# A change to a kernel

A Trainium2 kernel in raw Bass. Each change is traced through the code before it is run; then its result is given, and at the end why.

## The inputs

From the reference program:

~~~python
D_MODEL = 1024
BATCH = 1
SEQ = 1024
DEPTH = 1
DEC_BATCH = 1
DEC_SEQ = 64
PAST_LEN = 2048
CHUNK = 64
NH_A = 4
D_A = 1024
DH_A = D_A // NH_A
D_B = 1024
CONV_W = 31
D_FF = 2816
FFN_CONV_W = 3
EPS = 1e-6
SPLITS = [D_A, 2 * D_A, 3 * D_A, 4 * D_A, 4 * D_A + NH_A, 4 * D_A + 2 * NH_A, 4 * D_A + 2 * NH_A + 2 * D_B]
N_IN = 4 * D_A + 2 * NH_A + 2 * D_B + 2 * D_MODEL
kernel_name = 'mlstm_conformer_hybrid_stream'
_drawn_inputs = setup_inputs
def setup_inputs(seed: int = 0) -> dict:
    key = jax.random.key(seed)
    ks = jax.random.split(key, 32)
    nrm = jax.random.normal
    f32 = jnp.float32
    def gain(k, shape):
        return 1.0 + 0.05 * nrm(k, shape, f32)
    return {
        'x_prompt': nrm(ks[0], (BATCH, SEQ, D_MODEL), f32),
        'x_sample': nrm(ks[1], (DEC_BATCH, DEC_SEQ, D_MODEL), f32),
        'state_mlstm_C': 0.05 * nrm(ks[2], (DEPTH, DEC_BATCH, NH_A, DH_A, DH_A), f32),
        'state_mlstm_n': 0.1 * nrm(ks[3], (DEPTH, DEC_BATCH, NH_A, DH_A), f32),
        'state_mlstm_m': jax.random.uniform(ks[4], (DEPTH, DEC_BATCH, NH_A), f32, 0.0, 2.0),
        'cache_conv': 0.5 * nrm(ks[5], (DEPTH, DEC_BATCH, CONV_W - 1, D_B), f32),
        'cache_ffn_conv': nrm(ks[6], (DEPTH, DEC_BATCH, FFN_CONV_W - 1, 2 * D_FF), f32),
        'norm_mix_pre': gain(ks[7], (DEPTH, D_MODEL)),
        'norm_mix_post': gain(ks[8], (DEPTH, D_MODEL)),
        'norm_ffn_pre': gain(ks[9], (DEPTH, D_MODEL)),
        'norm_ffn_post': gain(ks[10], (DEPTH, D_MODEL)),
        'w_in': nrm(ks[11], (DEPTH, D_MODEL, N_IN), f32) * D_MODEL ** -0.5,
        'b_i': 0.1 * nrm(ks[12], (DEPTH, NH_A), f32),
        'b_f': jnp.linspace(3.0, 6.0, NH_A, dtype=f32)[None, :] + 0.1 * nrm(ks[13], (DEPTH, NH_A), f32),
        'mlstm_norm': gain(ks[14], (DEPTH, D_A)),
        'w_proj_a': nrm(ks[15], (DEPTH, D_A, D_MODEL), f32) * D_A ** -0.5,
        'conv_dw': nrm(ks[16], (DEPTH, CONV_W, D_B), f32) * CONV_W ** -0.5,
        'conv_b': 0.02 * nrm(ks[17], (DEPTH, D_B), f32),
        'conv_ln_g': gain(ks[18], (DEPTH, D_B)),
        'conv_ln_b': 0.02 * nrm(ks[19], (DEPTH, D_B), f32),
        'w_proj_b': nrm(ks[20], (DEPTH, D_B, D_MODEL), f32) * D_B ** -0.5,
        'b_proj_b': 0.02 * nrm(ks[21], (DEPTH, D_MODEL), f32),
        'b_merge': 0.1 * nrm(ks[22], (DEPTH, 2 * D_MODEL), f32),
        'w_out': nrm(ks[23], (DEPTH, D_MODEL, D_MODEL), f32) * D_MODEL ** -0.5,
        'w_up': nrm(ks[24], (DEPTH, D_MODEL, 2 * D_FF), f32) * D_MODEL ** -0.5,
        'ffn_dw': nrm(ks[25], (DEPTH, FFN_CONV_W, 2 * D_FF), f32) * FFN_CONV_W ** -0.5,
        'ffn_dw_b': 0.02 * nrm(ks[26], (DEPTH, 2 * D_FF), f32),
        'w_down': nrm(ks[27], (DEPTH, D_FF, D_MODEL), f32) * D_FF ** -0.5,
    }
def setup_inputs(seed=0):
    import zlib
    import numpy as np
    out = dict(_drawn_inputs(seed))
    spreads = {}
    factors = {'conv_ln_b': 4.615, 'ffn_dw_b': 3.501}
    for name, (base, spread) in spreads.items():
        noise = np.random.default_rng([zlib.crc32(name.encode()), seed]).standard_normal(out[name].shape)
        drawn = base * np.exp(spread * noise) if base else spread * noise
        out[name] = __import__('jax').numpy.asarray(drawn.astype(out[name].dtype))
    for name, factor in factors.items():
        out[name] = (out[name] * factor).astype(out[name].dtype)
    return out
~~~

## The kernel

This version passes the check below. Parts that the changes do not touch are left out, as marked.

~~~python
from contextlib import ExitStack
import concourse.bass as bass
from concourse import mybir
F32 = mybir.dt.float32
F32R = mybir.dt.float32r
ALU = mybir.AluOpType
ACT = mybir.ActivationFunctionType
P = 128
D = 1024
KB = D // P
SEQ, DEC = 1024, 64
S0 = SEQ
T = S0 + DEC
NC = 3
# ... lines 15 to 17 left out
NCHUNK = SEQ // L
NSTEP = NCHUNK + 1
# ... lines 20 to 22 left out
CE = (CW + 1) // 2
CO = CW // 2
NOP = 1 + CE + CO + CE + 3
# ... lines 26 to 34 left out
PV = {n: KB * j for j, n in enumerate(("pre", "post", "fpre", "fpost", "mnorm", "convb", "lng", "lnb",
# ... lines 36 to 39 left out
PHALF = {n: KB * j for j, n in enumerate(("lng", "lnb", "bga", "bgb"))}
def wd(c):
    return min(CH, T - c * CH)
def cut(c, at=0):
# ... lines 44 to 58 left out
XN = 4
XW = T // XN
WSLOTS = [(t, c) for c in range(XN) for t in START] + [(t, c) for t in IN_TILES[3:] for c in range(NC)]
N_A = 5
S_B = 3 * XN + 3 * (N_A - 3)
PAIRS_B = [("u", 2), ("k", 1), ("v", 1), ("u", 3), ("q", 1), ("k", 2), ("u", 4), ("v", 2), ("q", 2), ("u", 5), ("k", 3),
           ("v", 3), ("g", 0), ("u", 6), ("q", 3), ("g", 1), ("u", 7), ("g", 2), ("g", 3)]
NB = len(PAIRS_B)
# ... lines 67 to 81 left out
def b_at(i, prod, u):
    return S_B + 14 * i + order_b(i).index((prod, u)) + 1
def done(s):
    return s + 1 + (14 * NB if s >= S_B else 0)
# ... lines 86 to 88 left out
    on_ring = [prod for prod in POS if aslot(NB - 1, prod) in ((2 * n + 2) % 6, (2 * n + 3) % 6)]
    return max(b_at(NB - 1, prod, 1) for prod in on_ring) if on_ring else b_at(NB - 2, 3, 1)
def a_at(i, prod):
    return N_A + len(HI_ORDER) * i + HI_ORDER.index(prod) + 1
def hi_of(n):
# ... lines 94 to 101 stand in the diff
        slots.append(at)
        if r in SUM_AFTER:
            name, c = SUM_AFTER[r]
            slots.append(((name, 0), c))
    return slots
SLOTS = in_slots()
NS = len(SLOTS)
ND = NS + 14 * NB
SLOT = {(kind, k, c): s for s, ((kind, k), c) in enumerate(SLOTS)}
def last_slot(kind, k):
    return SLOT[kind, k, (XN if (kind, k) in START else NC) - 1]
# ... lines 113 to 119 left out
def is_last(s):
    t, c = SLOTS[s]
    return c == (XN if t in START else NC) - 1
STEPS = [(h, j) for h in range(NH) for j in range(NSTEP)]
FULL = [s for s, (t, c) in enumerate(SLOTS) if t[0] not in ("mu", "var")]
NTH_FULL = {s: r for r, s in enumerate(FULL)}
STEP_AT = [S_B + 22 + i for i in range(len(STEPS))]
STEP_IN = {at: i for i, at in enumerate(STEP_AT)}
STEPS_END = FULL[STEP_AT[-1] + 3]
def step_at(s, after):
    if s not in NTH_FULL:
        return None
    return STEP_IN.get(NTH_FULL[s] - after)
def rows_before(i):
    return sum(at + 3 < STEP_AT[i] for at in STEP_AT)
def scores_before(i):
# ... lines 136 to 145 stand in the diff
        e = NOP * k
        after_pair = [t for t in TAPS_AT if t >= e]
        slot = [r for r, t in enumerate(TAPS_SLOT) if t >= e]
        ahead = (after_pair[0] if after_pair else TAPS_SLOT[slot[0] + 2]) - e
    ops = [("d", i) for i in range(CO)]
    first = ops[:max(ahead - 1, 0)]
    assert ahead - 1 <= CO
    left = ops[len(first):]
    mixed = []
    for i in range(CE):
        mixed += [("a", i), ("e", i)]
        while left and len(left) * CE > (CE - 1 - i) * (CO - len(first)):
            mixed.append(left.pop(0))
# ... lines 159 to 165 stand in the diff
LO0 = N_IN - N_BY_DVE
AB_IN = [64 * len(range(p, NB, 2)) for p in range(2)]
ACC_IN = [16 * sum(1 for i in range(N_BY_DVE, n + 1) if i % 2 == n % 2) for n in range(N_IN)]
N_GATE = IN_TILES.index(("gate", 0))
GATE_END = SLOT["gate", 0, NC - 1]
def taps_of(t0, t1):
    while t0 < t1:
        k, j = divmod(t0, NOP)
        n = min(NOP - j, t1 - t0)
        yield k, j, j + n
        t0 += n
def taps_at(s):
    r = s - S_B
    return list(taps_of(TAPS_SLOT[r], TAPS_SLOT[r + 1])) if 0 <= r < len(TAPS_SLOT) - 1 else []
def convs_by(t0, t1):
# ... lines 181 to 193 stand in the diff
N_WO = 3
PB0, PA0, WO0 = N_IN, N_IN + KB, N_IN + 2 * KB
N_RING = WO0 + N_WO
W_B = WO0 + KB + 2 * FB
# ... lines 198 to 203 left out
def pcut(p, at=0):
# ... lines 205 to 211 left out
for j_, t_, p_ in PLAIN:
    plains += 2 if p_ == 3 else 1
    PLAIN_EVAC.append(plains)
# ... lines 215 to 220 left out
def pair_end(j):
    if j < N_PLAIN:
        return N_UP + max(q for q, at in enumerate(PLAIN) if at[0] == j) + 1
# ... lines 224 to 239 left out
def batch_of(b):
    return max(i for i, first in enumerate(G_BATCH) if first <= b)
# ... lines 242 to 246 left out
for s_, ((kind_, k_), c_) in enumerate(SLOTS):
    evacs += 4 if kind_ == "gate" else 2 if kind_ == "ua" and is_last(s_) else 1
    EVAC_AT.append(evacs)
def build(nc, x, wts, wdn, par, gate_par, c_in, conv_halo, ffn_halo, y_out, c_out, m_out,
# ... lines 251 to 269 left out
    class Room:
        def __init__(self, at):
            self.at = at
        def __call__(self, name, shape, dt=F32):
# ... lines 274 to 278 left out
            assert self.at <= 229368, (name, self.at)
# ... lines 280 to 283 left out
    fz = Room(at_rz)("fz", [P, 2 * KB, T])
    room = Room(at_w)
    fraw, flo, fhi = [], [], []
    for s in range(3):
        flo.append(Room(room.at)(f"flo{s}", [P, 1024], F32R))
        fraw.append(room(f"fraw{s}", [P, 1024]))
# ... lines 290 to 301 left out
    room.at = max(room.at, at_dead + 8 * XP[0][1])
    decs = room("decs", [P, NH, 16])
    halfs = room("halfs", [P, KB * len(PHALF)])
# ... lines 305 to 416 left out
    for at in (at_rz, at_rz + 8 * blk, at_s, at_s + 4 * blk, at_rz + 4 * blk, at_rz + 12 * blk):
# ... lines 418 to 424 left out
    with ExitStack() as ctx:
# ... lines 426 to 450 left out
        grp_done = sem("grp_done")
# ... lines 452 to 476 left out
        s_full = sem("s_full")
        kv_copied = sem("kv_copied")
        w_neg = sem("w_neg")
        w_exp = sem("w_exp")
        a_set = sem("a_set")
        nq_full = sem("nq_full")
# ... lines 483 to 500 left out
        nt_set = sem("nt_set")
        nth = sem("nth")
# ... lines 503 to 557 left out
        def _(sp):
# ... lines 559 to 625 left out
            def load_head(h):
# ... lines 627 to 632 left out
                else:
                    sp.wait_ge(qk_in, 96 * (h - 1))
                    sp.wait_ge(nq_full, NSTEP * (h - 1))
                for b in range(6):
                    sp.dma_start(qkv[h % 2][:, b, :], scr_qkv[h - 1, b]).then_inc(qk_in, 16)
            def pairs():
                for i, (kind, k) in enumerate(PAIRS_B):
                    was_v1 = i and PAIRS_B[i - 1][0] != "u"
                    nxt = i + 1 < NB
                    if nxt:
                        if i:
                            sp.wait_ge(grp_done, b_at(i - 1, 7, 1))
                        else:
                            sp.wait_ge(grp_done, done(S_B - 1 - NC))
# ... lines 647 to 667 left out
                    for j in range(KB):
                        if STORE_PAIR.get(j) == i - 1 and j + 2 < KB:
                            load_u(j + 2)
                    for j in range(KB):
                        if STORE_PAIR.get(j) == i:
                            store_conv(j)
                sp.wait_ge(grp_done, ring_free(N_A + 2))
                weights(N_A + 2)
            def load_nb(i):
                h, j = STEPS[i]
                sp.dma_start(nb[i % 2][:, :], scr_neg[h][step_cols(j)].partition_broadcast(P)).then_inc(nb_in[i % 2], 16)
# ... lines 679 to 684 stand in the diff
                        weights(tile + 3)
                    tile += 1
                if s == 3 * XN - 1:
                    sp.wait_ge(grp_done, done(s))
# ... lines 689 to 699 left out
                if s == GATE_END + 12:
# ... lines 701 to 703 left out
                    load_nb(0), load_nb(1)
# ... lines 705 to 709 left out
                if s == S_B + 2:
                    store_v1(NB - 1)
                    for j in range(KB):
                        if STORE_PAIR.get(j) == NB - 1 and j + 2 < KB:
                            load_u(j + 2)
                if s == S_B + 4:
# ... lines 716 to 728 left out
                if s == S_B:
                    pairs()
                i = step_at(s, 2)
                if i is not None and STEPS[i][1] == NCHUNK - 1:
                    sp.wait_ge(cupd, 2 * i + 2)
                    sp.dma_start(c_out[0][:, STEPS[i][0]], cb[0][:, :, :]).then_inc(cp_out, 16)
                i = step_at(s, 4)
                if i is not None:
                    h, j = STEPS[i]
# ... lines 738 to 747 left out
                i = step_at(s, 2)
                if s == GATE_END + 18:
                    load_head(1)
                if i is not None and STEPS[i][1] == NSTEP - 1 and STEPS[i][0] < 2:
                    load_head(STEPS[i][0] + 2)
# ... lines 753 to 773 stand in the diff
                        sp.wait_ge(z_out[j], 16 * len(STEPS) // 2)
                    sp.wait_ge(cp_out, 16 * NH)
                    sp.wait_ge(cd_out, 16 * NH)
                    sp.wait_ge(grp_done, done(s - 1))
                    sp.wait_ge(v1_out, 16 * V1_STORES[NB])
# ... lines 779 to 798 left out
            for m in range(KB):
                sp.dma_start(fz[:, KB + m, :], scr_ga[m]).then_inc(gate_in[m], 16)
# ... lines 801 to 904 left out
        def _(pool):
# ... lines 906 to 941 left out
            for s in range(NS):
# ... lines 943 to 947 left out
                if is_last(s) and SLOTS[s][0][0] not in ("mu", "var"):
# ... lines 949 to 951 left out
                    if N_BY_DVE <= tile + 2 < N_IN:
                        pool.wait_ge(grp_done, done(s))
# ... lines 954 to 960 left out
        def _(pe):
# ... lines 962 to 972 left out
            def first_product(b):
                hi, lo = fhi[0], flo[0]
# ... lines 975 to 1013 left out
            def scores(i):
# ... lines 1015 to 1033 left out
                mm.then_inc(s_full, 1)
            def values(i):
# ... lines 1036 to 1049 left out
                pe.matmul(bank(4, 0, VW), wt[p][:, :], vt[p][:, :], start=True, stop=True).then_inc(nq_full, 1)
# ... lines 1051 to 1080 left out
            def pairs():
                pe.wait_ge(x_log, XN)
                for i in range(NB):
                    for prod, u in order_b(i):
                        w = XP[2 * u][1]
                        e = 2 * i + u + 1
                        if prod in (1, 6, 7, 4):
# ... lines 1088 to 1094 left out
                            elif i == 0:
                                pe.wait_ge(t_free, EVAC_AT[S_B - 2 + u])
# ... lines 1097 to 1182 left out
            pe.wait_ge(zs_set, 2 * len(STEPS))
            pe.wait_ge(hn_set, len(STEPS))
# ... lines 1185 to 1217 left out
            for i, (m, p) in enumerate(WO_ORDER):
# ... lines 1219 to 1222 left out
                if m < N_WO:
                    hi, lo = fhi[(WO0 + m) % 3], flo[(WO0 + m) % 3]
                    if m not in seen:
                        pe.wait_ge(w_lo, OPS + WO0 + m + 1 - LO0)
                else:
                    hi, lo = xhi[m - N_WO], xlo[m - N_WO]
# ... lines 1229 to 1358 left out
        def _(act):
# ... lines 1360 to 1362 left out
            def minus(n):
                act.wait_ge(w_cast, 16 * (n + 1 - N_BY_DVE))
                act.activation(flo[n % 3][:, :], fhi[n % 3][:, :].bitcast(F32), ACT.Copy, scale=-1.0).then_inc(w_hi, 1)
# ... lines 1366 to 1375 left out
            def x_root(c):
                act.wait_ge(x_ms, c + 1)
                act.activation(rst[c][:, :], bank(2 + c, 0, XW), ACT.Ln, bias=eps[:, 0:1], scale=1.0 / D).then_inc(x_log, 1)
                act.wait_ge(x_log, c + 1)
                act.activation(rst[c][:, :], rst[c][:, :], ACT.Exp, scale=-0.5).then_inc(x_r, 1)
# ... lines 1381 to 1392 left out
            def scores(i):
# ... lines 1394 to 1401 left out
                act.wait_ge(w_neg, i + 1)
                act.activation(wt[p][:, :], wt[p][:, :], ACT.Exp).then_inc(w_exp, 1)
            def values(i):
                h, j = STEPS[i]
                p = i % 2
                if j:
                    act.wait_ge(nq_full, i + 1)
# ... lines 1409 to 1416 left out
            def rows_out(i):
# ... lines 1418 to 1422 left out
                for b in range(2):
                    act.activation(zs[p][:, b, :], bank(3, 256 + b * L, L), ACT.Copy,
                                   scale=mnq[:, 2 * h + b:2 * h + b + 1]).then_inc(zs_set, 1)
            def evac(s, kind, k, c):
                b = bank(s % 2, 0, width(s))
                act.wait_ge(grp_done, done(s))
                here = cols_of(s)
                if kind == "ua":
# ... lines 1431 to 1434 left out
                    if is_last(s):
                        act.activation(g[:, GS0:GW], b[:, n1:n1 + DEC], ACT.Copy, scale=0.5).then_inc(t_free, 1)
                elif kind == "ub":
                    if c == 0 and k:
                        act.wait_ge(glu_set, 2 * k)
                    if (kind, k) not in START:
                        act.activation(spl[0][:, here], b, ACT.Tanh, scale=0.5).then_inc(t_free, 1)
                    else:
                        act.activation(spl[0][:, here], b, ACT.Copy).then_inc(t_free, 1)
                elif kind == "gate":
                    if c == 0:
                        act.wait_ge(const_set, 15)
                    act.activation(r_i[0:NH, cut(c)], b[0:NH, :], ACT.Identity, bias=gpar[:, 0:1]).then_inc(t_free, 1)
# ... lines 1448 to 1451 left out
                elif kind in ("q", "k", "v"):
                    h = k // 2
                    at = 2 * "kvq".index(kind) + k % 2
                    act.activation(qkv[h % 2][:, at, cut(c)], b, ACT.Copy, scale=DH ** -0.5 if kind == "k" else 1.0)\
                        .then_inc(t_free, 1)
                elif kind in ("ga", "gb", "o"):
# ... lines 1458 to 1463 left out
                    bias = 0.0
                    if kind != "o":
                        at = PHALF["b" + kind] + k
                        bias = halfs[:, at:at + 1]
                    act.activation(spl[i % 2][:, cut(c)], b, ACT.Tanh, bias=bias, scale=0.5).then_inc(t_free, 1)
                    if kind == "gb" and c == NC - 1:
                        act.wait_ge(t_free, EVAC_AT[s])
                        act.activation(spl[i % 2][:, :], spl[i % 2][:, :], ACT.Copy, bias=0.5, scale=0.5).then_inc(spl_set, 1)
                elif kind == "mu":
                    act.activation(stat[:, cut(c)], b, ACT.Copy, scale=1.0 / P).then_inc(t_free, 1)
                else:
                    if c == 0:
                        act.wait_ge(xc_set, KB + 4)
                    act.activation(stat[:, cut(c)], b, ACT.Copy, scale=1.0 / D).then_inc(t_free, 1)
# ... lines 1478 to 1483 left out
            def a_minus(i, prod):
# ... lines 1485 to 1487 left out
                act.activation(alo[s][:, :], ahi[s][:, :].bitcast(F32), ACT.Copy, scale=-1.0).then_inc(w_hi, 1)
            def part_whole(u, which):
# ... lines 1490 to 1497 left out
                elif which == 1:
                    act.wait_ge(grp_done, done(S_B - 1))
# ... lines 1500 to 1504 left out
            def first_of(i):
                kind, k = PAIRS_B[i]
                if kind == "g":
                    act.wait_ge(c11_set, 2 * i + 2)
                    act.wait_ge(c12_set, 2 * i + 2)
                    at = PHALF["bga"] + k
                    act.activation(v0[i % 2][:, :], v0[i % 2][:, :], ACT.Tanh, bias=halfs[:, at:at + 1], scale=0.5).then_inc(spl_set, 1)
                elif kind == "k":
                    act.wait_ge(c11_set, 2 * i + 2)
                    act.wait_ge(c12_set, 2 * i + 2)
                    act.activation(v0[i % 2][:, :], v0[i % 2][:, :], ACT.Copy, scale=DH ** -0.5).then_inc(spl_set, 1)
            def second_of(i):
# ... lines 1517 to 1521 left out
                if kind == "k":
                    act.activation(v1[:, :], v1[:, :], ACT.Copy, scale=DH ** -0.5).then_inc(spl_set, 1)
                    return
                at = PHALF["bgb"] + k
                bias = halfs[:, at:at + 1] if kind == "g" else 0.0
                act.activation(v1[:, :], v1[:, :], ACT.Tanh, bias=bias, scale=0.5).then_inc(spl_set, 1)
                act.wait_ge(spl_set, SPL_AT[i] + 1)
                act.activation(v1[:, :], v1[:, :], ACT.Copy, bias=0.5, scale=0.5).then_inc(spl_set, 1)
# ... lines 1530 to 1536 left out
            def piece(i, prod, u):
                b = bank(2 * (i % 2) + u, 0, XP[2 * u][1])
                act.wait_ge(grp_done, b_at(i, prod, u))
                dst = v0[i % 2] if prod in (1, 6) else v1
                p = 2 * u + (prod in (6, 7))
                act.activation(dst[:, pcut(p)], b, ACT.Copy).then_inc({1: p1_set, 6: u2_set, 7: u3_set, 4: c21_set}[prod], 1)
            def pairs():
                part_whole(0, 1), part_whole(1, 1)
                for i in range(NB):
                    if V0_STORES[i % 2][i]:
                        act.wait_ge(spl_out[i % 2], 16 * V0_STORES[i % 2][i])
                    piece(i, 1, 0), piece(i, 1, 1)
                    if i == 0:
# ... lines 1550 to 1558 stand in the diff
                        act.wait_ge(glu_set, 4 + U_BEFORE[i])
                    piece(i, 7, 0)
                    if i + 1 < NB:
                        a_hi(i + 1, 1)
                    piece(i, 7, 1)
# ... lines 1564 to 1567 left out
                    piece(i, 4, 0), piece(i, 4, 1)
# ... lines 1569 to 1571 left out
                    for j in range(KB):
                        if STORE_PAIR.get(j) == i:
# ... lines 1574 to 1579 left out
            for s, ((kind, k), c) in enumerate(SLOTS):
                if s == S_B:
                    pairs()
                if s == S_B + 2:
# ... lines 1584 to 1592 left out
                i = step_at(s, 0)
                if i is not None:
                    scores(i)
                if s == MEAN_AT:
                    act.wait_ge(csq_set, KB)
                    act.activation(cacc[:, :], csum[:, :], ACT.Square, scale=KB ** -0.5).then_inc(csq_sq, 1)
                if s == DEV_AT:
# ... lines 1600 to 1612 left out
                if is_last(s) and kind not in ("mu", "var"):
# ... lines 1614 to 1626 left out
                if (kind, k) == START[1] and is_last(s):
                    act.wait_ge(t_free, EVAC_AT[s])
                    act.activation(spl[0][:, :], spl[0][:, :], ACT.Tanh, scale=0.5).then_inc(spl_set, 1)
                if s == SLOT["gate", 0, NC - 1] + 2:
# ... lines 1631 to 1633 left out
                    act.activation(r_t[0:NH, :], r_t[0:NH, :], ACT.Exp, scale=-1.0).then_inc(gate_act, 1)
                if s == SLOT["gate", 0, NC - 1] + 3:
                    act.wait_ge(gate_act, 2)
                    act.activation(r_t[0:NH, :], r_t[0:NH, :], ACT.Ln, bias=1.0).then_inc(gate_act, 1)
# ... lines 1638 to 1641 left out
                if s == GATE_END + 9:
                    act.activation(g4[64:64 + NH, :], row3[0:NH, :], ACT.Exp, scale=-1.0).then_inc(gate_act, 1)
                if s == GATE_END + 10:
                    act.activation(g4[96:96 + NH, :], r_i[0:NH, :], ACT.Exp).then_inc(gate_act, 1)
                if s == SLOT["var", 0, 2]:
                    act.wait_ge(t_free, EVAC_AT[s])
                    act.activation(stat[:, :], stat[:, :], ACT.Ln, bias=eps[:, 0:1]).then_inc(stat_set, 1)
                if s == SLOT["var", 0, 2] + 1:
                    act.wait_ge(stat_set, 1)
                    act.activation(stat[:, :], stat[:, :], ACT.Exp, scale=-0.5).then_inc(stat_set, 1)
                i = step_at(s, 3)
                if i is not None:
                    rows_out(i)
                i = step_at(s, 1)
                if i is not None:
# ... lines 1657 to 1669 stand in the diff
                    act.activation(rz[:, C_HI[j], :], fz[:, C_HI[j] + 1, :], ACT.Copy).then_inc(c_hi, 1)
            for n in range(KB):
                act.wait_ge(zo_set, n + 1)
                act.activation(rx[:, n, :], fx[:, KB + n, :], ACT.Copy).then_inc(zhi, 1)
                act.wait_ge(grp_done, G_PB + 3 * (n + 1))
                whole(PB0 + n + 2)
            act.preload_act_table_set("natural_log_exp_and_others")
            for n in range(KB):
                for c in range(NC):
                    act.wait_ge(mix_set, 3 * n + c + 1)
                    act.activation(rz[:, n, cut(c)], fz[:, KB + n, cut(c)], ACT.Copy).then_inc(mixhi, 1)
# ... lines 1681 to 1685 left out
            def root_of_sum(dst, b, n, w):
                act.wait_ge(o_ms, n)
                act.activation(dst[:, 0:w], bank(b, 0, w), ACT.Ln, bias=eps[:, 0:1], scale=1.0 / D).then_inc(o_log, 1)
                act.wait_ge(o_log, n)
                act.activation(dst[:, 0:w], dst[:, 0:w], ACT.Exp, scale=-0.5).then_inc(o_r, 1)
# ... lines 1691 to 1713 left out
            for i, (m, p) in enumerate(WO_ORDER):
# ... lines 1715 to 1718 left out
                act.activation(fa[:, m, pcut(p)], bank(i % 6, 0, pw(p)), ACT.Copy,
                               scale=pars[:, PV["post"] + m:PV["post"] + m + 1]).then_inc(o_set, 1)
# ... lines 1721 to 1745 left out
            def into(u, p, src, done):
                if p < 3:
                    act.activation(u[:, pcut(p, 2)], src, ACT.Copy).then_inc(done, 1)
                else:
                    n = SEQ - XP[3][0]
                    act.activation(u[:, 2 + XP[3][0]:2 + SEQ], src[:, 0:n], ACT.Copy).then_inc(done, 1)
                    act.activation(u[:, SEQ + 4:UBW], src[:, n:n + DEC], ACT.Copy).then_inc(done, 1)
# ... lines 1753 to 1768 left out
            def conv_first(j, t):
                u, cv = (ub1, cvb) if t else (ub0[j % 2], cva)
                if j < N_PLAIN:
                    act.wait_ge(plain_set, PLAIN_EVAC[max(q for q, at in enumerate(PLAIN) if at[0:2] == (j, t))])
# ... lines 1773 to 1905 left out
            def last_r(c):
# ... lines 1907 to 1913 left out
                act.activation(drt[c % 2][:, 0:w], drt[c % 2][:, 0:w], ACT.Exp, scale=-0.5).then_inc(o_r, 1)
            act.wait_ge(conv_done, 2 * FB)
            act.wait_ge(g_set, FB)
            for n in range(3 * KB):
# ... lines 1918 to 1935 left out
                act.activation(fd[c % 2][:, m, 0:w], bank(n % 6, 0, w), ACT.Copy,
                               scale=pars[:, PV["fpost"] + m:PV["fpost"] + m + 1]).then_inc(o_set, 1)
# ... lines 1938 to 1946 left out
        def _(dve):
            def rest(n):
                dve.wait_ge(w_hi, hi_of(n))
                if n == N_GATE:
                    lo, raw, hi = (t[n % 3][:, :].rearrange("p (k c) -> p k c", c=P)[:, :, P // 2:P] for t in (fhi, fraw, fhi))
                    dve.tensor_tensor(lo, raw, hi.bitcast(F32), ALU.subtract).then_inc(w_lo, 1)
# ... lines 1953 to 1961 left out
            def x_norm(c):
                dve.wait_ge(x_r, c + 1)
                for k in range(KB):
                    dve.scalar_tensor_tensor(fn[:, k, xcut(c)], fx[:, KB + k, xcut(c)], pars[:, PV["pre"] + k:PV["pre"] + k + 1], rst[c][:, :],
                                             ALU.mult, ALU.mult).then_inc(x32, 1)
# ... lines 1967 to 1979 left out
            dve.tensor_scalar(mnq[:, :], pars[:, PV["mnorm"]:PV["mnorm"] + KB], 0.25 * DH ** 0.5, None, ALU.mult).then_inc(half_set, 1)
# ... lines 1981 to 2008 left out
            def gate_exponents():
# ... lines 2010 to 2018 left out
                dve.tensor_scalar(r_t[0:NH, 0:L], r_f[0:NH, 0:L], -1.0, None, ALU.mult).then_inc(neg_set, 1)
# ... lines 2020 to 2027 left out
                dve.tensor_scalar(r_f[0:NH, :], r_f[0:NH, :], -1.0, None, ALU.mult).then_inc(neg_set, 1)
# ... lines 2029 to 2042 left out
            def exponents(i):
# ... lines 2044 to 2046 left out
                if i >= 2:
                    dve.wait_ge(nq_full, i - 1)
                at = 16 * j + h
                dve.scalar_tensor_tensor(wt[p][:, :], nb[p][:, :], gt[:, at:at + 1], mask[:, :], ALU.add, ALU.min)\
                    .then_inc(w_neg, 1)
            def scores(i):
                p = i % 2
                dve.wait_ge(w_exp, i + 1)
                dve.wait_ge(s_full, i + 1)
                dve.tensor_tensor(wt[p][:, :], bank(3, 0, L), wt[p][:, :], ALU.mult).then_inc(a_set, 1)
            def values(i):
# ... lines 2058 to 2063 left out
                else:
                    dve.wait_ge(nq_full, i + 1)
# ... lines 2066 to 2070 left out
                dve.scalar_tensor_tensor(sm[p][:, 0:1], den, -1.0, den, ALU.mult, ALU.max).then_inc(dsm, 1)
# ... lines 2072 to 2077 left out
                dve.tensor_tensor(sm[p][:, 5:6], sm[p][:, 2:3], sm[p][:, 2:3], ALU.mult).then_inc(dsm, 1)
# ... lines 2079 to 2086 left out
                for b in range(2):
                    if j:
                        dve.scalar_tensor_tensor(c[:, b, :], c[:, b, :], decs[:, h, j:j + 1], bank(6 + b, 0, VW),
                                                 ALU.mult, ALU.add).then_inc(cupd, 1)
# ... lines 2091 to 2102 left out
            def gated_pair(i):
# ... lines 2104 to 2107 left out
                dve.tensor_tensor(v[:, :], v[:, :], v1[:, :], ALU.mult).then_inc(glu_set, 1)
            def conv_op(k, n):
# ... lines 2110 to 2112 left out
                done = (NOP - 2) * k
                at, q = PDW + k * CW, PV["convb"] + k
                bias = pars[:, q:q + 1]
# ... lines 2116 to 2124 left out
                elif kind != "c":
# ... lines 2126 to 2129 left out
                    if i:
                        dve.wait_ge(tap, done + CONV_ORDER[k].index((kind, i - 1)) + 1)
                        dve.scalar_tensor_tensor(acc, src[:, i:i + w], tapw, acc, ALU.mult, ALU.add).then_inc(tap, 1)
                    else:
                        if kind == "e":
                            dve.wait_ge(tap, done + 1)
# ... lines 2136 to 2138 left out
                        dve.tensor_scalar(acc, src[:, i:i + w], tapw, None, ALU.mult).then_inc(tap, 1)
                elif i == 0:
                    dve.wait_ge(tap, done + NOP - 3)
                    dve.scalar_tensor_tensor(odd, odd, bias, f_d[:, 1:AH + 1], ALU.add, ALU.subtract).then_inc(tap, 1)
                elif i == 1:
                    dve.wait_ge(tap, done + NOP - 2)
                    dve.tensor_tensor(odd, odd, even, ALU.subtract).then_inc(conv_fin, 1)
                else:
                    dve.wait_ge(conv_fin, 2 * k + 1)
                    dve.scalar_tensor_tensor(even, even, bias, f_d[:, 0:AH], ALU.add, ALU.add).then_inc(conv_fin, 1)
# ... lines 2149 to 2151 left out
            def add_sum(k):
                dve.wait_ge(conv_fin, 2 * k + 2)
                dve.wait_ge(c16_set, 1)
                dve.tensor_tensor(cacc[:, :], cacc[:, :], c16[:, :], ALU.subtract).then_inc(xc_set, 1)
                dve.wait_ge(xc_set, k + 1)
                if k:
                    dve.wait_ge(csum_set, k)
                    dve.tensor_tensor(csum[:, :], csum[:, :], cacc[:, :], ALU.add).then_inc(csum_set, 1)
                else:
                    dve.tensor_copy(csum[:, :], cacc[:, :]).then_inc(csum_set, 1)
# ... lines 2162 to 2168 left out
            def row_means():
                dve.wait_ge(csq_sq, KB + 1)
                dve.wait_ge(csq_set, KB)
                dve.scalar_tensor_tensor(csum[:, :], csum[:, :], 1.0 / KB, c16[:, :], ALU.mult, ALU.add).then_inc(csum_set, 1)
                dve.tensor_tensor(csq[:, :], csq[:, :], cacc[:, :], ALU.subtract).then_inc(csq_set, 1)
            def deviations():
                dve.wait_ge(t_free, EVAC_AT[last_slot("mu", 0)])
# ... lines 2176 to 2182 left out
            def row_variances():
                dve.wait_ge(csq_sq, KB + 2)
                dve.scalar_tensor_tensor(csq[:, :], cacc[:, :], float(KB), csq[:, :], ALU.mult, ALU.add).then_inc(csq_set, 1)
            def pair_sums(i, last=False):
                a11, a12, a21, a22, s1, s2, s4 = (araw[aslot(i, prod)][:, :] for prod in (1, 2, 7, 4, 5, 6, 3))
                if last:
# ... lines 2189 to 2191 left out
                    else:
                        dve.wait_ge(grp_done, done(S_B - 1 - NC))
# ... lines 2194 to 2196 left out
                dve.wait_ge(grp_done, b_at(i - 1, 6, 1) if i else done(3 * XN - 1))
# ... lines 2198 to 2237 left out
                dve.wait_ge(grp_done, b_at(i, prod, u))
                dve.wait_ge({2: p1_set, 3: u2_set, 5: u3_set}[prod], 2 * i + u + 1)
                f = dst[:, pcut(p)]
                dve.tensor_tensor(f, f, bank(at, 0, pw(p)), ALU.add).then_inc({2: c11_set, 3: c12_set, 5: c22_set}[prod], 1)
# ... lines 2242 to 2248 stand in the diff
                part_rest(0, 2), part_rest(1, 2)
                a_rest(0, 7), a_rest(0, 3)
                for i in range(NB):
                    t0, t1 = TAPS_AT[i], TAPS_AT[i + 1]
                    if i:
                        piece_onto(i - 1, 3, 0), piece_onto(i - 1, 3, 1)
                    if i and PAIRS_B[i - 1][0] == "u":
                        some_taps(t0, t0 + 5)
                        gated_pair(i - 1)
# ... lines 2258 to 2263 stand in the diff
                    piece_onto(i, 5, 0), piece_onto(i, 5, 1)
                    if i + 1 < NB:
                        pair_sums(i + 1, True)
                    piece_onto(i, 2, 0), piece_onto(i, 2, 1)
# ... lines 2268 to 2278 left out
            for s, ((kind, k), c) in enumerate(SLOTS):
# ... lines 2280 to 2287 left out
                if s == 16:
# ... lines 2289 to 2291 left out
                    some_taps(0, TAPS_AT[0])
                if s == S_B:
# ... lines 2294 to 2301 left out
                if s == GATE_END + 11:
                    dve.wait_ge(gate_act, 6)
                    dve.tensor_copy(drow[:, 0:NCHUNK], g4[32:32 + NH, L - 1:SEQ:L]).then_inc(gate_dve, 1)
                    dve.tensor_copy(drow[:, NCHUNK:NSTEP], g4[32:32 + NH, T - 1:T]).then_inc(gate_dve, 1)
                if s == GATE_END + 17:
                    gate_columns()
                i = step_at(s, 0)
                if i is not None:
                    exponents(i)
                    scores(i)
                if s and is_last(s - 1) and SLOTS[s - 1][0][0] not in ("mu", "var"):
# ... lines 2313 to 2317 left out
                for todo in taps_at(s):
                    taps(*todo)
                    if todo[2] == NOP:
                        add_sum(todo[0])
                if s == LN_AT:
                    add_square(KB - 1)
                if s == MEAN_AT:
# ... lines 2325 to 2331 stand in the diff
                    dve.wait_ge(c_hi, j + 1)
                    dve.tensor_tensor(rz[:, C_HI[j] + 1, :], fz[:, C_HI[j] + 1, :], rz[:, C_HI[j], :].bitcast(F32),
                                      ALU.subtract).then_inc(c_lo, 1)
                j = PASS2.get(s)
                if j is not None:
                    if j == 0:
                        dve.wait_ge(stat_set, 2)
# ... lines 2339 to 2349 stand in the diff
                i = step_at(s, 1)
                if i is not None:
                    values(i)
            for n in range(KB):
                for c in range(NC):
# ... lines 2355 to 2360 left out
                    dve.scalar_tensor_tensor(f, bank(i % 6, 0, wd(c)), pars[:, q:q + 1], f, ALU.add, ALU.mult)\
# ... lines 2362 to 2364 left out
                    if c == 1:
                        dve.wait_ge(blk_in[n], 48)
                        z = fx[:, KB + n, :]
                        dve.scalar_tensor_tensor(z, fx[:, n, :], 1.0, z, ALU.add, ALU.mult).then_inc(zo_set, 1)
# ... lines 2369 to 2371 left out
            def mixed(n, c):
# ... lines 2373 to 2376 left out
                mix = fz[:, KB + n, cut(c)]
                dve.scalar_tensor_tensor(mix, mix, 1.0, bank(i % 6, 0, wd(c)), ALU.add, ALU.mult).then_inc(mix_step, 1)
# ... lines 2379 to 2392 left out
            def residual(p):
# ... lines 2394 to 2396 left out
                for h in range(2):
                    f = fa[:, 4 * h:4 * h + 4, pcut(p)]
                    xh = xc[p % 2][:, 4 * h:4 * h + 4, 0:w]
                    dve.tensor_tensor(f, f, ra[:, 0:w].unsqueeze(1).broadcast_to([P, 4, w]), ALU.mult).then_inc(o_scaled, 1)
# ... lines 2401 to 2407 left out
            def normed(p):
                dve.wait_ge(o_r, 2 * p + 2)
                w = pw(p)
                for k in range(KB):
                    q = PV["fpre"] + k
                    dve.scalar_tensor_tensor(fa[:, k, pcut(p)], xc[p % 2][:, k, 0:w], pars[:, q:q + 1], rb[:, 0:w],
                                             ALU.mult, ALU.mult).then_inc(hn32, 1)
# ... lines 2415 to 2419 left out
            def up_lo(j, turn):
                s = j % 2
                dve.wait_ge(w_hi, OPS_HI - OPS + lo_of(j, turn))
                if j < N_PLAIN:
                    lo, raw, hi = ulo[s][:, :], uraw[s][:, :], uhi[s][:, :]
                elif turn == 2:
                    lo, raw, hi = slo[s][:, :], sraw[s][:, :], shi[s][:, :]
                else:
                    at = slice(512 * (turn - 1), 512 * (turn - 1) + 1024)
                    lo, raw, hi = ulo[s][:, at], uraw[s][:, at], uhi[s][:, at]
                    dve.wait_ge(asum, 4 * NB + 4 * (j - N_PLAIN) + 4)
                dve.tensor_tensor(lo, raw, hi.bitcast(F32), ALU.subtract).then_inc(w_lo, 1)
# ... lines 2432 to 2509 left out
            def conv_rest(j, t):
# ... lines 2511 to 2514 left out
                dve.scalar_tensor_tensor(cv[:, :], u[:, 1:UBW - 1], pars[:, at + 1:at + 2], cv[:, :],
                                         ALU.mult, ALU.add).then_inc(conv_step, 1)
                dve.wait_ge(conv_step, n + 1)
                dve.scalar_tensor_tensor(cv[:, :], u[:, 0:UBW - 2], pars[:, at:at + 1], cv[:, :],
                                         ALU.mult, ALU.add).then_inc(conv_done, 1)
            def gated_unit(j):
                dve.wait_ge(conv_done, 2 * j + 1)
                dve.wait_ge(gelu_set, j + 1)
                dve.tensor_tensor(cva[:, :], cva[:, :], cvb[:, :], ALU.mult).then_inc(g_set, 1)
            def onto(u, p, src, done):
                if p < 3:
                    dve.tensor_tensor(u[:, pcut(p, 2)], u[:, pcut(p, 2)], src, ALU.add).then_inc(done, 1)
                else:
                    n = SEQ - XP[3][0]
                    f = u[:, 2 + XP[3][0]:2 + SEQ]
                    dve.tensor_tensor(f, f, src[:, 0:n], ALU.add).then_inc(done, 1)
                    f = u[:, SEQ + 4:UBW]
                    dve.tensor_tensor(f, f, src[:, n:n + DEC], ALU.add).then_inc(done, 1)
# ... lines 2533 to 2603 left out
            def scaled(c):
# ... lines 2605 to 2608 left out
                for h in range(2):
                    f = fd[c % 2][:, 4 * h:4 * h + 4, 0:w]
                    dve.tensor_tensor(f, f, drt[c % 2][:, 0:w].unsqueeze(1).broadcast_to([P, 4, w]), ALU.mult).then_inc(o_scaled, 1)
# ... lines 2612 to 2639 left out
def kernel(**inputs):
# ... lines 2641 to 2653 left out
    at = 4 * D
# ... lines 2655 to 2698 left out
    for name, a in (("x", xt), ("wts", wts), ("wdn", wdn), ("par", par), ("gate_par", gate_par), ("c_in", c_in),
                    ("conv_halo", conv_halo), ("ffn_halo", ffn_halo)):
        arrays[name] = np.ascontiguousarray(a)
        args.append(nc.dram_tensor(name, a.shape, F32, kind="ExternalInput").ap())
    for name, shape in (("y_out", (P, KB, T)), ("c_out", (2, P, NH, 2, VW)),
                        ("m_out", (NH, 2)), ("conv_tail", (2, P, KB, HALO)), ("ffn_tail", (P, 8 * FB))):
        args.append(nc.dram_tensor(name, shape, F32, kind="ExternalOutput").ap())
# ... lines 2706 to 2717 left out
~~~

## The check

Each version is built for the chip and then run in the instruction-level simulator with its race detector on. The run must end, and the outputs must be finite and agree with the reference within bounds. A version can fail by a data race, a semaphore race, a deadlock, NaN or inf, wrong values, a read of memory that it has not written, or a refusal by the build. The simulator fills memory that was never written with NaN and refuses most reads of bytes that still belong to an earlier tile.

## Change 1, to the kernel above

~~~diff
--- before.py
+++ after.py
@@ -94,8 +94,14 @@
     return n + 1 + (OPS_HI if n >= N_A else 0)
 def rest_of(n):
     return n + 1 + (OPS if n >= N_A else 0)
-SUM_AFTER = {S_B + 43: ("mu", 0), S_B + 44: ("mu", 1), S_B + 45: ("mu", 2),
-             S_B + 48: ("var", 0), S_B + 49: ("var", 1), S_B + 50: ("var", 2)}
+TAPS_AT = [6, 12, 27, 42] + [50 + 15 * i for i in range(NB - 4)] + [282]
+assert len(TAPS_AT) == NB + 1
+TAPS_SLOT = [TAPS_AT[NB]]
+while TAPS_SLOT[-1] < NOP * KB:
+    TAPS_SLOT.append(min(TAPS_SLOT[-1] + (0 if len(TAPS_SLOT) in (8, 9) else 5 if len(TAPS_SLOT) < 23 else 3), NOP * KB))
+CONV_END = len(TAPS_SLOT)
+SUM_AFTER = {S_B + CONV_END + 1 + c: ("mu", c) for c in range(NC)}
+SUM_AFTER.update({S_B + CONV_END + 6 + c: ("var", c) for c in range(NC)})
 def in_slots():
     slots = []
     for r, at in enumerate(WSLOTS):
@@ -136,10 +142,6 @@
     return sum(at <= STEP_AT[i] + 3 for at in STEP_AT)
 def step_cols(j):
     return slice(j * L, (j + 1) * L) if j < NCHUNK else slice(T - L, T)
-TAPS_AT = [6] + [12 + 15 * i for i in range(NB)]
-TAPS_SLOT = [TAPS_AT[NB]]
-while TAPS_SLOT[-1] < NOP * KB:
-    TAPS_SLOT.append(min(TAPS_SLOT[-1] + (0 if len(TAPS_SLOT) in (8, 9) else 4 if len(TAPS_SLOT) < 23 else 3), NOP * KB))
 def conv_order(k):
     ahead = 0
     if k:
@@ -159,7 +161,6 @@
     return [("s", 0)] + first + mixed + [("c", 0), ("c", 1), ("c", 2)]
 CONV_ORDER = [conv_order(k) for k in range(KB)]
 assert all(len(ops) == NOP for ops in CONV_ORDER)
-CONV_END = len(TAPS_SLOT)
 N_BY_DVE = 8
 BY_POOL = [sum(1 for i in range(N_BY_DVE, N_IN) if i % 3 == s) for s in range(3)]
 C_STORED = 32 * KB // 2
@@ -181,13 +182,13 @@
     return [k for k in range(KB) if t0 < NOP * (k + 1) <= t1]
 STORE_PAIR = {k: i for i in range(NB) for k in convs_by(TAPS_AT[i], TAPS_AT[i + 1])}
 STORE_SLOT = {k: S_B + r + 1 for r in range(len(TAPS_SLOT) - 1) for k in convs_by(TAPS_SLOT[r], TAPS_SLOT[r + 1])}
-assert CONV_END <= 42, CONV_END
-LN_AT = FULL[S_B + 42]
-MEAN_AT = FULL[S_B + 43]
-DEV_AT = FULL[S_B + 47]
-PASS2 = {FULL[S_B + at]: k for k, at in enumerate((52, 53, 55, 56, 58, 60, 61, 62))}
-PASS2_IN = {0: 50, 1: 50, 2: 51, 3: 52, 4: 54, 5: 59, 6: 59, 7: 59}
-C_HI = (0, 2, 4, 12, 14, 6, 8, 10)
+assert CONV_END <= 32, CONV_END
+LN_AT = FULL[S_B + CONV_END]
+MEAN_AT = FULL[S_B + CONV_END + 1]
+DEV_AT = FULL[S_B + CONV_END + 5]
+PASS2 = {FULL[S_B + at]: k for k, at in enumerate((CONV_END + 11, CONV_END + 13, 50, 52, 54, 59, 60, 61))}
+PASS2_IN = {0: CONV_END + 9, 1: CONV_END + 9, 2: 49, 3: 49, 4: 50, 5: 58, 6: 58, 7: 59}
+C_HI = (12, 14, 0, 2, 4, 6, 8, 10)
 TANH_OUT = [t for t in IN_TILES if t[0] in ("ga", "gb", "o")]
 UBW = 2 + SEQ + 2 + DEC
 CVW = UBW - 2
@@ -679,6 +680,10 @@
             tile = 0
             stored = 0
             for s, ((kind, k), c) in enumerate(SLOTS):
+                i = step_at(s, 1)
+                if i is not None and i + 2 < len(STEPS):
+                    sp.wait_ge(w_neg, i + 1)
+                    load_nb(i + 2)
                 if is_last(s) and kind not in ("mu", "var"):
                     if tile + 3 < N_A or tile + 3 >= N_IN:
                         sp.wait_ge(grp_done, done(s))
@@ -753,21 +758,18 @@
                 i = step_at(s, 1)
                 if i is not None:
                     h, j = STEPS[i]
-                    if i + 2 < len(STEPS):
-                        sp.wait_ge(w_neg, i + 1)
-                        load_nb(i + 2)
                     if j == 3 and h:
                         sp.wait_ge(cd_out, 16 * h)
                         sp.dma_start(cb[1][:, :, :], c_in[:, h]).then_inc(cb_in, 16)
                 for j, at in PASS2_IN.items():
                     if s == FULL[S_B + at]:
-                        if j == 0:
+                        if C_HI[j] >= 12:
                             for n in range(2):
                                 sp.wait_ge(tail_out[n], 32 * KB // 2)
                                 sp.wait_ge(c_sto[n], C_STORED)
-                        if C_HI[j] >= 12:
                             sp.wait_ge(csq_set, KB + 2)
-                        sp.wait_ge(grp_done, done(s - 1))
+                        else:
+                            sp.wait_ge(nq_full if C_HI[j] in (4, 10) else s_full, NSTEP * (3 if C_HI[j] < 6 else 4))
                         sp.dma_start(fz[:, C_HI[j] + 1, :], scr_c[j]).then_inc(blk_in[j], 16)
                 if s == FULL[STEP_AT[-1] + 4] + 1:
                     for j in range(2):
@@ -1550,9 +1552,9 @@
                         part_whole(0, 2), part_whole(1, 2)
                     else:
                         first_of(i - 1)
-                    piece(i, 6, 0), piece(i, 6, 1)
                     if STORE_PAIR.get(0) == i:
                         conv_shift()
+                    piece(i, 6, 0), piece(i, 6, 1)
                     if i and PAIRS_B[i - 1][0] != "u":
                         act.wait_ge(v1_out, 16 * V1_STORES[i])
                     elif i:
@@ -1657,13 +1659,9 @@
                     values(i)
                 j = PASS2.get(s)
                 if j is not None:
-                    at, hi = PHALF["lng"] + j, C_HI[j]
-                    act.wait_ge(nt_set, 2 * j + 2)
-                    act.activation(fz[:, hi, :], fz[:, hi + 1, :], ACT.Tanh, bias=halfs[:, at + KB:at + KB + 1],
-                                   scale=halfs[:, at:at + 1]).then_inc(nth, 1)
-                    act.wait_ge(nth, 2 * j + 1)
-                    act.activation(fz[:, hi + 1, :], fz[:, hi + 1, :], ACT.Identity, bias=halfs[:, at + KB:at + KB + 1],
-                                   scale=halfs[:, at:at + 1]).then_inc(nth, 1)
+                    hi = C_HI[j]
+                    act.wait_ge(nt_set, 3 * j + 3)
+                    act.activation(fz[:, hi, :], fz[:, hi + 1, :], ACT.Tanh).then_inc(nth, 1)
                 j = PASS2.get(s - 1)
                 if j is not None:
                     act.wait_ge(nc32, j + 1)
@@ -2242,7 +2240,7 @@
             def some_taps(t0, t1):
                 for k, j0, j1 in taps_of(t0, t1):
                     taps(k, j0, j1)
-                    if j1 == NOP:
+                    if j1 == NOP and k:
                         add_sum(k)
             def pairs():
                 part_rest(0, 1), part_rest(1, 1)
@@ -2258,6 +2256,8 @@
                         some_taps(t0 + 5, t1 - 2)
                     else:
                         some_taps(t0, t1)
+                    if STORE_PAIR.get(0) == i:
+                        add_sum(0)
                     if i + 1 < NB:
                         pair_sums(i + 1)
                         a_rest(i + 1, 1)
@@ -2325,7 +2325,7 @@
                     row_means()
                 if s == DEV_AT:
                     deviations()
-                if s == FULL[S_B + 48]:
+                if s == FULL[S_B + CONV_END + 6]:
                     row_variances()
                 j = PASS2.get(s - 2)
                 if j is not None:
@@ -2339,11 +2339,14 @@
                     dve.wait_ge(blk_in[j], 16)
                     t = fz[:, C_HI[j] + 1, :]
                     dve.tensor_tensor(t, t, cdev[:, :], ALU.add).then_inc(nt_set, 1)
-                    dve.wait_ge(nt_set, 2 * j + 1)
+                    dve.wait_ge(nt_set, 3 * j + 1)
                     dve.tensor_tensor(t, t, stat[:, :], ALU.mult).then_inc(nt_set, 1)
+                    at = PHALF["lng"] + j
+                    dve.wait_ge(nt_set, 3 * j + 2)
+                    dve.tensor_scalar(t, t, halfs[:, at:at + 1], halfs[:, at + KB:at + KB + 1], ALU.mult, ALU.add).then_inc(nt_set, 1)
                 j = PASS2.get(s - 1)
                 if j is not None:
-                    dve.wait_ge(nth, 2 * j + 2)
+                    dve.wait_ge(nth, j + 1)
                     hi = C_HI[j]
                     dve.scalar_tensor_tensor(fz[:, hi + 1, :], fz[:, hi, :], 1.0, fz[:, hi + 1, :], ALU.add, ALU.mult)\
                         .then_inc(nc32, 1)
~~~

### Trace

1. Hunks in order.
 - Tap tables move up. `TAPS_AT` gets irregular steps, `TAPS_SLOT` takes 5 a slot instead of 4, and `SUM_AFTER` follows `CONV_END`.
 - The old definitions are deleted.
 - `LN_AT`, `MEAN_AT`, `DEV_AT`, `PASS2`, `PASS2_IN` and `C_HI` are re-derived.
 - SP: `load_nb(i + 2)` moves to the top of the slot.
 - SP: the `fz` loads lose `grp_done` and gain `s_full`/`nq_full`.
 - ACT: `conv_shift()` goes before `piece(i, 6, ·)`.
 - ACT: pass 2 has one Tanh without bias or scale; `nth` counts 1 per block.
 - DVE: `add_sum(0)` leaves `some_taps` and runs after the pair's taps up to `t1 - 2`.
 - DVE: `row_variances` slot moves; a `tensor_scalar` is added, so `nt_set` counts 3 per block.

2. Tables. NB=19, CE=16, CO=15, NOP=51, 408 ops. `TAPS_AT` has 4+15+1=20 entries, which meets the assert: 6, 12, 27, 42, 50, 65, ..., 260, 282. `TAPS_SLOT` starts at 282; seven fives give 317, two zeros hold it, thirteen fives give 382 at length 23, and nine appends reach 408 at length 32. `CONV_END`=32 meets `assert CONV_END <= 32`. NOP, KB, NB, S_B and NC exist above the new place.

3. `conv_order` asserts `ahead - 1 <= CO`. Ends 51, 102, 153, 204, 255 meet 65, 110, 155, 215, 260: ahead 14, 8, 2, 11, 5. For 306 the first slot entry is 307 at index 5, and index 7 is 317: 11. For 357, index 17 is 357 and index 19 is 367: 10. The largest, 14, needs 13 of 15 "d" ops, so the assert holds.

4. Does moving `add_sum(0)` let conv 1 overwrite `cacc`? `STORE_PAIR[0]` is now 4, since 50 < 51 <= 65. Pair 4 runs ops 50..64: op 50 closes conv 0, then come "s" and d0..d12 of conv 1. Those 14 ops are exactly `ahead`; "a" and "e" ops begin at op 65, in pair 5. `add_sum(0)` stands inside pair 4, before them. `f_d` was last needed by op 50 itself. Ops following a finished conv inside its pair already had this form with 51..56, so the "d" ops leave the finished result alone.

5. Can ACT and DVE lock in pair 4? ACT: `piece(4, 1, ·)`, `first_of(3)`, `conv_shift()`, `piece(4, 6, ·)`. DVE: `piece_onto(3, 3, ·)`, ops 50..54, `gated_pair(3)`, more taps, `add_sum(0)`. `conv_shift`'s body is left out; what it can need of conv 0 is `conv_fin` 2, from op 50, which precedes `gated_pair(3)`. `piece_onto(3, 3, ·)` waits `u2_set` from pair 3. `add_sum(0)` waits `c16_set`, and ACT reaches that without anything DVE does after op 50. There is no cycle. `if j1 == NOP and k` keeps the sums of k=1..4 in place, and k=0 is summed once.

6. Stores and reloads: `STORE_PAIR` is {0:4, 1:7, 2:10, 3:14, 4:17}. `load_u(j + 2)` falls in SP pairs 5, 8, 11, 15, 18, while convs 2..6 begin in pairs 7, 10, 14, 17 and slot S_B+4. The pairs that make u2..u6 are 0, 3, 6, 9, 13, all earlier. `STORE_SLOT` is S_B+5, S_B+17, S_B+31, against conv 7 starting at S_B+17.

7. Row statistics. Old offsets: LN 42, mean 43, mu 43..45, dev 47, variances 48, var 48..50, first pass-2 block 52. New: 32, 33, 33..35, 37, 38, 38..40, 43. Every gap is kept except the last, which changes from +10 to +11 after LN. The Exp on `stat` runs at `SLOT["var", 0, 2] + 1`, which is FULL[S_B+41], and block 0 waits `stat_set` 2 at 43. All sums come after the last tap slot S_B+30, so tap slots are not shifted.

8. Pass-2 counts. Block j: add, wait 3j+1, mult, wait 3j+2, `tensor_scalar`, and ACT waits 3j+3. For j=7 that is 22, 23, 24, all reachable. `nth` is j+1, one increment each. The two pointer scalars from `halfs` are fp32 [P,1] in SBUF; the Trainium skill's VectorE page asks that two such scalars share a dtype, and they do. Value: t = 0.5·(g·n+b), then (1+tanh t)·t, the same function as before. `halfs` was filled long before and has been used by ACT for gates. Aliasing: ACT reads t after `nt_set` 3j+3, and DVE rewrites it only after `nth`.

9. Are the loads into blocks 1, 3, 5 (j=2, 3, 4) ordered after the head-2 reads? `qkv` index is 2·"kvq".index+k%2, so if it lies over blocks 0..11, k, v, q of an even head are 0-1, 2-3, 4-5. Steps: STEP_AT is S_B+22+i. With 36 steps (`NSTEP`=9), head 2 ends with i=26 at S_B+48. Loads at 49 wait `s_full` 27 for k and v; at 50 `nq_full` 27 for q. `mm.then_inc(s_full, 1)` closes `scores`, so PE reads issued there precede it, matmuls completing in program order. `values` multiplies `wt` with `vt`, a transposed copy, with `kv_copied` beside it, so v itself appears to be read in `scores`. `load_head` overwrites all six blocks on `nq_full` alone, which supports q ending there. Head 3 uses 36 of each, at 58, 58, 59. The transposes themselves are not printed.

10. Do these SP waits deadlock? At S_B+50 SP wants `nq_full` 27, which needs step 26: its nb went out at step 24's turn, and z stores up to step 24 lie ahead in the same slot. Nothing step 26 needs is issued by SP later. At S_B+59 `nq_full` 36 needs step 35 only; `rows_out(33)` needs z of step 31, stored at S_B+57. The moved `load_nb` waits `w_neg` i+1, set at the head of DVE's previous slot, and now precedes the other waits, so it blocks less.

11. Blocks 13 and 15 are loaded at S_B+41 on `tail_out`, `c_sto` and `csq_set` KB+2; the removed wait was `grp_done` of s-1. What did it cover? PE's var matmuls of S_B+38..40, which read the row sums of squares. If `csq` lay in those blocks this would be a race; its address is left out. `csq_set` KB+2 is the end of `row_variances`, the last reader of `cacc`; mu reads of `csum` end before `deviations`, which waits `t_free`. So only `csq` itself would be exposed, and no printed line places it there. `ACT`'s writes to 12 and 14 come after `stat_set` 2, hence after the var groups.

12. `C_HI` order: the `c_hi`, `c_lo` and `blk_in` uses printed index by j through `C_HI`, so the permutation carries. The `c_sto` waits stay before every `scr_c` read, since j=0 is a block of at least 12 and SP runs in order.

13. Weighing: asserts hold, counts match, and no cycle was found. The riskiest new access is the early load of `fz` blocks 13 and 15 without `grp_done`; `sp.wait_ge(csq_set, KB + 2)` closes it for everything printed except a possible `csq` overlay. Next come the blocks loaded on `s_full`, closed by `mm.then_inc(s_full, 1)` ending `scores`. The forecast is a pass, with a data race as the alternative.

Verdict before the run: it passes the check (chance of passing: 77 in 100).

### Result

The version passed the check. It also gave the right result on a Trainium2 chip.

## Why change 1 passed

A near version deadlocked:

~~~text
DeadlockException: Deadlock detected!
simulate(): machine quiescent with 12 timeline(s) still parked — deadlock:
  Core 0: DVE waits for ACT, ACT waits for PE, PE waits for DVE.
  Core 0: DVE is stuck at I-22488 (EventSemaphore, just before kernel.py:2054): w_exp (Sem162) is 17 and must be >= 18. ACT I-18012 (Activation, kernel.py:1405) would add 1, but comes 5 instructions after I-18005, where ACT is stuck; 18 more instructions would add to it.
  Core 0: ACT is stuck at I-18005 (EventSemaphore, just before kernel.py:1479): grp_done (Sem128) is 326 and must be >= 327. PE I-7275 (Matmult, kernel.py:1149) would add 1, but PE is stuck at it; 453 more instructions would add to it.
[cut]
~~~

From that version to this one:

~~~diff
--- before.py
+++ after.py
@@ -2326,5 +2326,5 @@
                 if s == DEV_AT:
                     deviations()
-                if s == FULL[S_B + 48]:
+                if s == FULL[S_B + CONV_END + 6]:
                     row_variances()
                 j = PASS2.get(s - 2)
~~~

The tightest place is `row_variances()`, the step that finishes `csq` and adds its last `csq_set`. `SUM_AFTER` now inserts the var groups directly after full slots S_B+38 to S_B+40. With S_B = 18 and three mu slots earlier, FULL[S_B + 38] is slot 59 and the first var group is slot 60. `if s == FULL[S_B + CONV_END + 6]:` makes DVE run `row_variances` in slot 59, before anything of slot 60 is needed. Its own wait, `csq_sq` KB+2, likely comes from ACT work at `DEV_AT`, S_B+37.

The near version kept `FULL[S_B + 48]`. Its message fits exactly: ACT waits for `grp_done` 327 = 60+1+266, which is `done(60)`, the evacuation of var group 0. PE is stuck at a matmul that would add it, waiting for DVE; PE's wait is not printed, but `row_variances` is all that the two versions place differently and its only increment is `csq_set`, so that is what PE lacks. DVE is already at step 17, slot FULL[S_B + 39] = 61, where `scores` waits `w_exp` 18. ACT reaches that Exp only after slot 60. `row_variances` lay nine full slots further on DVE, so the ring closes.

The rule comes from the code and the message: each engine runs its slots in order, so a producer must not stand behind a wait that needs its consumer.

The trace in hindsight. Step 7 decided it: it listed "38, 38..40" for the variances and the var groups and found the old gap kept. It did not run the cycle that a later `row_variances` would close, so the real risk was met by arithmetic only; step 13 named other accesses as riskiest.

Step 9 is false in "on `nq_full` alone": the printed branch of `load_head` also has `sp.wait_ge(qk_in, 96 * (h - 1))`.

Recounted and right: 20 entries in `TAPS_AT`, `CONV_END` 32, ahead values up to 14, `nt_set` up to 24.

Step 5 rested on the unseen body of `conv_shift`, step 9 on unseen transposes and step length, step 11 on the unseen address of `csq`. The run shows no race or deadlock there in the simulator; the chip's right result is one run and proves no ordering.

To carry over. When a schedule table moves a consumer's slot, recompute the slot of each producer that is placed by its own constant, and check that every in-order engine reaches it before waiting, through other engines, on that consumer.
